# A change to a kernel

A Trainium2 kernel in raw Bass. Each change is traced through the code before it is run; then its result is given, and at the end why.

## The inputs

From the reference program:

~~~python
D_MODEL = 1024
BATCH = 1
SEQ = 256
DEPTH = 2
GRID_W = 64
CTX_LEN = 256
N_MIXERS = 2
N_GDN_LAYERS = (DEPTH + 1) // 2
N_SWA_LAYERS = DEPTH // 2
GDN_HEADS = 8
GDN_DK = D_MODEL // GDN_HEADS
GDN_DV = GDN_DK
GDN_WIDTH = GDN_HEADS * GDN_DK
GDN_CONV = 5
GDN_CHUNK = 64
GDN_IN_WIDTH = 4 * GDN_WIDTH + 4 * GDN_HEADS
SWA_Q_HEADS = 16
SWA_KV_HEADS = 4
SWA_GROUP = SWA_Q_HEADS // SWA_KV_HEADS
SWA_HEAD_DIM = D_MODEL // SWA_Q_HEADS
SWA_Q_WIDTH = SWA_Q_HEADS * SWA_HEAD_DIM
SWA_KV_WIDTH = SWA_KV_HEADS * SWA_HEAD_DIM
WINDOW = 128
ATTN_BLOCK = 128
ROPE_BASE = 10000.0
ROPE_AXIS_DIM = SWA_HEAD_DIM // 2
PEER_HEADS = 8
N_KEYS = 128
N_EXPERTS = N_KEYS * N_KEYS
PEER_TOPK = 16
PEER_D_KEY = 256
PEER_HALF = PEER_D_KEY // 2
PEER_BLOCK = 128
ADA_CHUNKS = 6
RMS_EPS = 1e-6
NEG_INF = -1e30
F32 = jnp.float32
DEPTH_2 = 1
EPS = 1e-6
ROPE_THETA = 10000.0
NEG = -1e30
M_HEADS = 4
M_DQK = 64
M_DV = 128
M_CHUNK = 64
M_CONV = 4
M_QK = M_HEADS * M_DQK
M_V = M_HEADS * M_DV
def setup_inputs(seed=0):
    out = dict(first_inputs(seed))
    for name, value in second_inputs(seed + 1).items():
        if name != "x":
            out[name + "_2"] = value
    return out
def setup_inputs(seed=0):
    import zlib
    import numpy as np
    out = dict(_drawn_inputs(seed))
    spreads = {}
    factors = {'norm1_g': 3.672,
     'gdn_norm_g': 4.63,
     'swa_sinks': 64.0,
     'norm1_w_2': 4.556,
     'm_conv_b_2': 64.0,
     'm_igate_b_2': 64.0,
     'm_out_norm_w_2': 23.82,
     'q_norm_w_2': 8.0,
     'kcmp_norm_w_2': 41.208,
     'kslc_norm_w_2': 22.202,
     'kwin_norm_w_2': 8.0,
     'cmp_k_pe_2': 50.835,
     'cmp_v_pe_2': 36.863,
     'merge_gate_b_2': 22.861,
     'norm2_w_2': 11.156,
     'ffn_conv_b_2': 22.906}
    for name, (base, spread) in spreads.items():
        noise = np.random.default_rng([zlib.crc32(name.encode()), seed]).standard_normal(out[name].shape)
        drawn = base * np.exp(spread * noise) if base else spread * noise
        out[name] = jnp.asarray(drawn.astype(out[name].dtype))
    for name, factor in factors.items():
        out[name] = (out[name] * factor).astype(out[name].dtype)
    return out
~~~

## The kernel

This version passes the check below. Parts that the changes do not touch are left out, as marked.

~~~python
from contextlib import ExitStack
import numpy as np
import concourse.bass as bass
from concourse import mybir
F32 = mybir.dt.float32
F32R = mybir.dt.float32r
U32 = mybir.dt.uint32
ALU = mybir.AluOpType
ACT = mybir.ActivationFunctionType
AX = mybir.AxisListType
MUL, ADD, SUB, MAX = ALU.mult, ALU.add, ALU.subtract, ALU.max
BIG = 1e30
# ... lines 13 to 15 left out
AHEAD = 3
# ... lines 17 to 20 left out
        self.after = {}
# ... lines 22 to 24 left out
    def then_inc(self, signal, event, by=1):
        signal.value += by
        signal.after[event] = signal.value
        if self.ins is not None:
            self.ins.then_inc(signal.handle, by)
# ... lines 30 to 43 left out
    def dma(self, dst, src):
        return Op(self.e.dma_start(dst, src) if self.real else None)
class Vec(Queue):
    def tt(self, out, a, b, op):
        return Op(self.e.tensor_tensor(out, a, b, op) if self.real else None)
    def ts(self, out, a, s1, s2, op0, op1=None):
        if not self.real:
            return Op(None)
        if op1 is None:
            return Op(self.e.tensor_scalar(out, a, s1, s2, op0))
        return Op(self.e.tensor_scalar(out, a, s1, s2, op0, op1))
    def stt(self, out, a, s, b, op0, op1):
        if not self.real:
            return Op(None)
        return Op(self.e.scalar_tensor_tensor(out=out, in0=a, scalar=s, in1=b, op0=op0, op1=op1))
    def cp(self, out, a):
        return Op(self.e.tensor_copy(out, a) if self.real else None)
    def red(self, out, a, op):
        return Op(self.e.tensor_reduce(out, a, AX.X, op) if self.real else None)
# ... lines 63 to 73 left out
    def act(self, out, a, func, bias=0.0, scale=1.0, acc=None):
        if not self.real:
            return Op(None)
        if acc is None:
            return Op(self.e.activation(out, a, func, bias=bias, scale=scale))
        return Op(self.e.activation(out, a, func, bias=bias, scale=scale, accum_out=acc))
    def cp(self, out, a, scale=1.0):
        return Op(self.e.activation(out, a, ACT.Copy, scale=scale) if self.real else None)
class Pe(Queue):
    def mm(self, out, l, r, start, stop, skip=False):
        return Op(self.e.matmul(out, l, r, start=start, stop=stop, skip_group_check=skip) if self.real else None)
    def tr(self, out, a, ident):
        return Op(self.e.transpose(out, a, ident) if self.real else None)
    def mm3(self, out, l, r, start, stop, skip=False):
        self.mm(out, l[0], r[0], start, False, skip=skip)
        self.mm(out, l[0], r[1], False, False, skip=skip)
        return self.mm(out, l[1], r[0], False, stop, skip=skip)
# ... lines 91 to 100 left out
    at, out = 0, {}
# ... lines 102 to 111 left out
CONST, NCONST = columns([("ident", 128), ("ones", 128), ("bones", 128), ("iota", 128)])
GDNC, NGDNC = columns([("negI", 128), ("triF", 128), ("triB", 128), ("U", 128), ("L", 128)]
                      + [(f"m{d}{s}", 128) for d in range(2) for s in range(7)])
SWAC, NSWAC = columns([("perm", 128), ("cos", 256), ("sin", 256), ("mask", 512)])
NSAC, NNSAC = columns([("perm", 128), ("cos", 256), ("sin", 256), ("caus", 256), ("cadd", 30),
# ... lines 117 to 128 stand in the diff
            out.append(((name, j), d[name][c * 128:(c + w) * 128, :].rearrange("(c p) n -> p c n", p=128),
                        w * n, False))
            c += w
    for l in range(2):
        for n in range(12):
            for q in range(4):
                src = d["ada"][l, 256 * q:256 * q + 256, 512 * n:512 * n + 512]
                out.append((("ada", l, n, q), src.rearrange("(c p) n -> p c n", p=128), 1024, False))
# ... lines 137 to 155 stand in the diff
    add("k_w1", 4, whole=True)
    add("v_w1", 4, whole=True)
    add("up_m", 4)
    add("up_n", 4)
    add("w_out2", 8)
    add("ffn_up", 44, order=[(n // 2) + 22 * (n % 2) for n in range(44)])
    add("ffn_dn", 22)
    return out
# ... lines 164 to 169 stand in the diff
        size = 4
        for n in shape[1:]:
            size *= n
        at = self.at
        self.at = (at + size + 31) // 32 * 32
        assert self.at <= self.nc.sbuf_usable_end, (name, self.at)
        stack.callback(self.back, at)
        if name not in self.made:
            self.made[name] = self.nc.alloc_sbuf_tensor_at(name, list(shape), dt, offset=at)
# ... lines 179 to 184 stand in the diff
        self.made = {}
    def __call__(self, name):
        if name not in self.made:
            self.made[name] = Signal(self.nc.alloc_semaphore(name))
# ... lines 189 to 192 left out
def program(nc, d):
    mem = Memory(nc)
    signals = Signals(nc)
    with ExitStack() as ctx:
        bank = [ctx.enter_context(nc.psum_tensor(f"ps{i}", [128, 512], F32)) for i in range(8)]
# ... lines 198 to 201 left out
def issue(nc, d, mem, S, bank, real, ctx):
# ... lines 203 to 207 left out
    alloc = mem.alloc
    def pair(st, name, shape):
        return alloc(st, name + "h", shape, F32R), alloc(st, name + "l", shape, F32R)
    def bc(ap, shape):
        return ap.broadcast_to(shape)
    def v4(ps):
        return ps[:, :].rearrange("p (c t) -> p c t", c=4)
    met = [S("met_pe"), S("met_act"), S("met_dve"), S("met_pool")]
    def meet(tag):
        for e, s in zip((pe, act, dve, pool), met):
            e.drain().then_inc(s, tag)
        for e in (pe, act, dve, pool):
            for s in met:
                e.wait_ge(s, tag)
    XT = alloc(ctx, "XT", [128, 8, 512])
# ... lines 223 to 228 left out
    hi = alloc(ctx, "hi", [128, AHEAD, 1024], F32R)
# ... lines 230 to 236 left out
    ident, ones, bones, iota = cc("ident"), cc("ones"), cc("bones"), cc("iota")
    s_in = S("inputs_loaded")
    s_eps = S("eps_set")
    act.dma(small[:, :], d["small"]).then_inc(s_in, "small", 16)
    act.dma(cst[:, :], d["cst"]).then_inc(s_in, "cst", 16)
    act.dma(XT[:, :, :], d["xT"]).then_inc(s_in, "x", 16)
# ... lines 243 to 247 left out
    stream = plan(d)
    at = {t[0]: i for i, t in enumerate(stream)}
# ... lines 250 to 253 left out
    s_hi, s_lo_dve, s_lo_pool, s_used = S("hi_ready"), S("lo_ready_dve"), S("lo_ready_pool"), S("tile_used")
    def slot(i):
        return i % (RING + MORE) if i < DEEP else i % RING
    before, pair_of, pair_before = {}, {}, {}
    inside, n_pairs, in_pair = {}, 0, {}
    for i, (_, _, _, whole) in enumerate(stream):
        before[i] = inside.get(slot(i))
        inside[slot(i)] = i
        if not whole:
            k = n_pairs % AHEAD
            n_pairs += 1
            pair_of[i], pair_before[i] = k, in_pair.get(k)
            in_pair[k] = i
# ... lines 267 to 273 stand in the diff
            if j is not None:
                if j in release:
                    sp.wait_ge(*release[j])
                elif whole(j):
                    sp.wait_ge(s_used, j)
                else:
                    sp.wait_ge(lo_signal(j), j)
            dst = slots[slot(i)][:, 0:w]
            if len(src.shape) == 3:
                dst = dst.rearrange("p (a b) -> p a b", a=src.shape[1])
            sp.dma(dst, src).then_inc(arrived[slot(i)], i, 16)
    release = {}
    split = {"hi": 0, "lo": 0}
    def hi_to(i):
        while split["hi"] <= min(i, len(stream) - 1):
# ... lines 289 to 294 left out
            if pair_before[t] is not None:
                act.wait_ge(s_used, pair_before[t])
            act.cp(hi[:, k, 0:w], slots[slot(t)][:, 0:w]).then_inc(s_hi, t)
    def lo_to(i):
        while split["lo"] <= min(i, len(stream) - 1):
# ... lines 300 to 306 left out
            e.tt(lo[:, k, 0:w], slots[slot(t)][:, 0:w], hi[:, k, 0:w].bitcast(F32), SUB).then_inc(lo_signal(t), t)
    def tile(i):
        pe.wait_ge(lo_signal(i), i)
        return hi[:, pair_of[i], :], lo[:, pair_of[i], :]
    def proj_pe(tiles, h, a, z, ps, free):
        for n, i in enumerate(tiles):
            w = tile(i)
            free(n)
            for c in range(8):
                cs = slice(c * 128, (c + 1) * 128)
# ... lines 317 to 320 left out
    def down_pe(tiles, rhs, banks):
        for n, i in enumerate(tiles):
            w = tile(i)
            r = rhs(n)
            for m in range(8):
                cs = slice(m * 128, (m + 1) * 128)
# ... lines 327 to 329 left out
    def tok_pe(name, n, steps, h, tiles, ps, free):
        c = 0
        for j, w in enumerate(steps):
# ... lines 333 to 337 left out
            for q in range(w):
                ws = (x[0][:, q * n:(q + 1) * n], x[1][:, q * n:(q + 1) * n])
                for tt in tiles:
                    ts = slice(tt * 128, (tt + 1) * 128)
# ... lines 342 to 366 left out
            def tensor():
                for c in range(8):
                    pe.wait_ge(s_sq, (name, c))
                    pe.mm(bank[b][:, 0:w], ones, sq[c % 2][:, :], c == 0, c == 7).then_inc(s_sum, (name, c))
# ... lines 371 to 464 left out
    def mods(l, q, j):
        return gsc[:, l, q, :, j], mod[:, l, 24 * q:24 * q + 8, j], mod[:, l, 24 * q + 16:24 * q + 24, j]
    def residual(banks, w, a, gate, tag):
        s_res = S("residual")
        per = 512 // w
# ... lines 470 to 584 left out
    def gdn_norms(st, name, srcs, scales, then=None, finish=()):
# ... lines 586 to 631 left out
        s_mm, s_copy, s_vec, s_mask = S("head_mm"), S("head_copied"), S("head_vec"), S("head_masked")
# ... lines 633 to 889 left out
    def gdn_out(O, zT):
        s_oh, s_ol, s_add = S("gdn_out_hi"), S("gdn_out_lo"), S("gdn_added")
        first = at[("gdn_out", 0)]
        with ExitStack() as st:
            OP = pair(st, "h_o", [128, 8, 512])
            def gated(n):
                dve.wait_ge(S("gdn_norm_inverse"), ("h_n", n))
                dve.stt(O[:, n, :], O[:, n, :], sm("gng")[:, 0:1], zT[:, n, :], MUL, MUL).then_inc(s_ol, ("gated", n))
                if n:
                    low(n - 1)
            def low(n):
                dve.wait_ge(s_oh, n)
                dve.tt(OP[1][:, n, :], O[:, n, :], OP[0][:, n, :].bitcast(F32), SUB).then_inc(s_ol, n)
            def round_():
                for n in range(8):
                    act.wait_ge(s_ol, ("gated", n))
# ... lines 906 to 909 left out
            def tensor():
                def free(n):
                    if n >= 4:
                        pe.wait_ge(s_add, n - 4)
                for n in proj_pe([first + n for n in range(8)], OP, 0, 512, lambda n: bank[n % 4], free):
                    pass
            def scalar():
                hi_to(first + 7 + AHEAD - 1)
            def vector():
                for n in range(8):
                    lo_to(first + n + AHEAD - 1)
                    ps = bank[n % 4]
                    dve.wait_ge(s_used, first + n)
                    dve.stt(XT[:, n, 0:256], ps[:, 0:256], g0[:, n:n + 1], XT[:, n, 0:256], MUL, ADD)
                    dve.stt(XT[:, n, 256:512], ps[:, 256:512], g1[:, n:n + 1], XT[:, n, 256:512], MUL, ADD).then_inc(s_add, n)
            tensor()
# ... lines 926 to 1055 stand in the diff
                dve.wait_ge(s_pick, (name, "bits", q))
# ... lines 1057 to 1235 stand in the diff
        first = at[("swa_in", 0)]
        out = at[("swa_out", 0)]
        W = 5
        with ExitStack() as st:
            h = pair(st, "s_h", [128, 8, 512])
# ... lines 1241 to 1245 left out
            act.dma(c_[:, :], d["swac"]).then_inc(s_load, 0, 16)
# ... lines 1247 to 1257 left out
            stt = alloc(st, "s_st", [128, 16, 6, 2])
# ... lines 1259 to 1261 left out
            def projected():
                def swap(n):
# ... lines 1264 to 1266 left out
                    src = qr[:, n, :] if n < 8 else kr[:, n - 8, 0:256]
                    pe.mm(bank[4 + n % 2][:, 0:256], sk("perm"), src, True, True).then_inc(s_sin, n)
                def free(n):
# ... lines 1270 to 1476 left out
        first = at[("w_in2", 0)]
        pad = [alloc(st, f"b_pad{i}", [128, 259]) for i in range(2)]
        acc = [alloc(st, f"b_acc{i}", [128, 256]) for i in range(2)]
        def tensor():
            for n in proj_pe([first + n for n in range(32)], h, 0, 256, lambda n: bank[n % 4],
                             lambda n: pe.wait_ge(s_out, n - 4) if n >= 4 else None):
                pass
            tok_pe("w_mv", 512, [2, 2, 2, 2], h, range(2), lambda tt: bank[4 + tt], lambda tt: None)
            tok_pe("w_tok", 288, [3, 3, 2], h, range(2), lambda tt: bank[6 + tt], lambda tt: None)
# ... lines 1486 to 1542 left out
        s_vec, s_act, s_mm = S("memory_vec"), S("memory_act"), S("memory_mm")
# ... lines 1544 to 1677 left out
        s_sq, s_mm, s_vec = S("heads_square"), S("heads_mm"), S("heads_vec")
# ... lines 1679 to 1724 left out
        s_load, s_vec, s_hid, s_mm = S("compress_loaded"), S("compress_vec"), S("compress_hidden"), S("compress_mm")
# ... lines 1726 to 1785 left out
        s_qk, s_vec, s_act = S("sparse_mm"), S("sparse_vec"), S("sparse_act")
# ... lines 1787 to 1928 left out
        def scalar():
            hi_to(up_n[3] + AHEAD - 1)
            act.wait_ge(s_y, "y")
            act.cp(yp[0][:, :, :], y[:, :, :]).then_inc(s_yh, 0)
            hi_to(out[7] + AHEAD - 1)
# ... lines 1934 to 1953 left out
    def mlp():
        s_pad, s_conv, s_gelu = S("mlp_padded"), S("mlp_conv"), S("mlp_gelu")
        s_prod, s_high, s_out = S("mlp_product"), S("mlp_hi"), S("output_stored")
        up = [at[("ffn_up", (n // 2) + 22 * (n % 2))] for n in range(44)]
        dn = [at[("ffn_dn", n)] for n in range(22)]
        with ExitStack() as st:
# ... lines 1960 to 1995 left out
            def gelu(n):
                act.wait_ge(s_conv, n)
                if n >= 3:
                    act.wait_ge(s_prod, n - 3)
                act.act(gl[n % 3][:, :], acc[n % 3][:, :], ACT.Gelu, bias=sm("fcb")[:, n:n + 1]).then_inc(s_gelu, n)
# ... lines 2001 to 2003 left out
            def vector():
# ... lines 2005 to 2007 left out
                def product(n):
                    dve.wait_ge(s_used, up[2 * n + 1])
                    dve.wait_ge(s_gelu, n)
                    dve.tt(pr[n % 3][:, :], bank[(2 * n + 1) % 8][:, 0:256], gl[n % 3][:, :], MUL).then_inc(s_prod, n)
                def low(n):
                    dve.wait_ge(s_high, n)
                    dve.tt(av[1][:, n, :], pr[n % 3][:, :], av[0][:, n, :].bitcast(F32), SUB).then_inc(s_prod, ("low", n))
                for n in range(22):
# ... lines 2016 to 2018 left out
                    if n >= 3:
                        dve.wait_ge(s_gelu, n - 3)
                    dve.ts(a[:, :], p[:, 0:256], cw[:, 3 * n:3 * n + 1], None, MUL).then_inc(s_conv, (n, 0))
                    for q in range(1, 3):
                        dve.wait_ge(s_conv, (n, q - 1))
                        dve.stt(a[:, :], p[:, q:q + 256], cw[:, 3 * n + q:3 * n + q + 1], a[:, :], MUL,
                                ADD).then_inc(s_conv, (n, q) if q < 2 else n)
# ... lines 2026 to 2035 left out
                dve.wait_ge(s_used, dn[21])
# ... lines 2037 to 2040 left out
            sp_store = S("residual")
            sync()
            sp.wait_ge(sp_store, "mlp")
# ... lines 2044 to 2053 stand in the diff
    f = np.float32
    part, free = i[:, None], i[None, :]
    cst = {"ident": np.eye(128), "ones": np.ones((128, 128)), "bones": (part // 64 == free // 64) * 1.0,
           "iota": np.tile(i, (128, 1)) * 1.0}
    gd = {"negI": -np.eye(128), "triF": (part <= free) * 1.0, "triB": (part >= free) * 1.0,
# ... lines 2059 to 2098 left out
def layout(x):
# ... lines 2100 to 2102 left out
    def up(w):
        n = w.shape[-1] // 128
        return w.reshape(8, 128, n, 128).transpose(2, 1, 0, 3).reshape(n, 128, 1024)
# ... lines 2106 to 2128 left out
    xt = np.concatenate([a["x"][0], a["ctx"][0]], 0).T.reshape(8, 128, 512).transpose(1, 0, 2)
# ... lines 2130 to 2172 left out
~~~

## The check

Each version is built for the chip and then run in the instruction-level simulator with its race detector on. The run must end, and the outputs must be finite and agree with the reference within bounds. A version can fail by a data race, a semaphore race, a deadlock, NaN or inf, wrong values, a read of memory that it has not written, or a refusal by the build. The simulator fills memory that was never written with NaN and refuses most reads of bytes that still belong to an earlier tile.

## Change 1, to the kernel above

~~~diff
--- before.py
+++ after.py
@@ -117,12 +117,12 @@
                        ("cmul", 30), ("triF", 128)])
 def plan(d):
     out = []
-    def add(name, n, lead=(), order=None, whole=False, tag=()):
+    def add(name, n, lead=(), order=None, whole=False):
         for i in order or range(n):
             src = d[name]
             for j in lead:
                 src = src[j]
-            out.append(((name, *lead, *tag, i), src[i], 1024, whole))
+            out.append(((name, *lead, i), src[i], 1024, whole))
     def tok(name, n, steps):
         c = 0
         for j, w in enumerate(steps):
@@ -137,19 +137,15 @@
     add("gdn_in", 32)
     out.append((("gdn_ab",), d["gdn_ab"].rearrange("(c p) n -> p c n", p=128), 256, True))
     add("gdn_out", 8)
-    def peer(l, j):
-        add("wq", 16, (l,), tag=(j,))
-        out.append((("u", l, j, 0), d["u"][l, 0], 1024, False))
-        for i in range(128):
-            if i < 127:
-                out.append((("u", l, j, i + 1), d["u"][l, i + 1], 1024, False))
-            out.append((("v", l, j, i), d["v"][l, i], 1024, False))
-    peer(0, 0)
-    peer(0, 1)
+    def peer(l):
+        add("wq", 16, (l,))
+        add("u", 128, (l,))
+        add("v", 128, (l,))
+    peer(0)
     add("swa_in", 10)
     tok("swa_v", 256, [4, 4])
     add("swa_out", 8)
-    peer(1, 0)
+    peer(1)
     add("w_in2", 32)
     tok("w_mv", 512, [2, 2, 2, 2])
     tok("w_tok", 288, [3, 3, 2])
@@ -164,6 +160,7 @@
 class Memory:
     def __init__(self, nc):
         self.nc = nc
+        self.scratch = {}
         self.at = (nc.sbuf_base + 63) // 64 * 64
         self.made = {}
     def alloc(self, stack, name, shape, dt=F32):
@@ -179,6 +176,10 @@
         return self.made[name]
     def back(self, at):
         self.at = at
+    def hbm(self, name, shape):
+        if name not in self.scratch:
+            self.scratch[name] = self.nc.dram_tensor(name, shape, F32, kind="Internal").ap()
+        return self.scratch[name]
 class Signals:
     def __init__(self, nc):
         self.nc = nc
@@ -267,7 +268,7 @@
     def whole(i):
         return stream[i][3]
     def lo_signal(i):
-        return s_lo_pool if stream[i][0][0] == "wq" else s_lo_dve
+        return s_lo_pool if stream[i][0][0] in ("wq", "u") else s_lo_dve
     def sync():
         for i, (_, src, w, _) in enumerate(stream):
             j = before[i]
@@ -926,130 +927,229 @@
             scalar()
             vector()
             meet("gdn_out")
-    def peer(l, j, name):
-        a = 256 * j
-        scale, shift, gate = mods(l, 1, j)
-        s_keys = S("keys_loaded")
+    def peer(l, a, z, name):
+        w = z - a
+        nt = w // 128
+        halves = [(b, b + 256, mods(l, 1, b // 256)) for b in range(a, z, 256)]
+        A = mem.hbm(f"{name}A", (16, 128, 8, w))
+        G = mem.hbm(f"{name}G", (w // 32, 128, 128, 32))
         with ExitStack() as st:
-            h = pair(st, f"{name}h", [128, 8, 256])
-            GT = alloc(st, f"{name}G", [128, 256, 128])
-            keys = GT[:, 0:16, :].rearrange("p a b -> p (a b)")
-            act.dma(keys, d["keys"][l]).then_inc(s_keys, name, 16)
-            modulated(name, h, a, a + 256, [(a, a + 256, scale, shift)], 7)
+            h = pair(st, f"{name}h", [128, 8, w])
+            ga = [alloc(st, f"{name}ga{i}", [128, w]) for i in range(3)]
+            av = [pair(st, f"{name}av{i}", [128, w]) for i in range(2)]
             with ExitStack() as s1:
-                I1, I2, GA = (alloc(s1, f"{name}i{i}", [128, 256]) for i in range(3))
-                peer_route(l, j, name, h, GT, keys, I1, I2, GA)
-                peer_gates(name, GT, I1, I2, GA)
-            peer_experts(l, j, name, h, GT, gate)
-    def peer_route(l, j, name, h, GT, keys, I1, I2, GA):
+                R = alloc(s1, f"{name}R", [128, 7 * 2048 + 2320 * nt])
+            Ag = [alloc(st, f"{name}Ag{i}", [128, 8, w]) for i in range(2)]
+            Gg = [alloc(st, f"{name}Gg{i}", [128, w // 32, 8, 32]) for i in range(2)]
+            act.dma(R[:, 8192:10240], d["keys"][l]).then_inc(S("keys_loaded"), name, 16)
+            modulated(name, h, a, z, [(b, e, m[0], m[1]) for b, e, m in halves], 7)
+            groups = peer_groups(name, A, G, Ag, Gg)
+            peer_up(l, nt, name, h, A, G, R, ga, groups)
+            peer_down(l, nt, name, Ag, Gg, av, halves, groups)
+    def peer_groups(name, A, G, Ag, Gg):
+        s_ag = [S("act_loaded0"), S("act_loaded1")]
+        s_gg = [S("gates_loaded0"), S("gates_loaded1")]
+        def load(k):
+            act.dma(Ag[k % 2][:, :, :], A[k]).then_inc(s_ag[k % 2], (name, k), 16)
+            act.dma(Gg[k % 2][:, :, :, :], G[:, :, 8 * k:8 * k + 8, :].rearrange("b p i t -> p b i t")).then_inc(
+                s_gg[k % 2], (name, k), 16)
+        return load
+    def peer_up(l, nt, name, h, A, G, R, ga, groups):
         s_keys, s_q, s_score, s_top = S("keys_loaded"), S("query_copied"), S("score_sum"), S("routed")
         s_pick, s_exp, s_turn = S("picked"), S("gate_exp"), S("route_turned")
-        Gf = GT[:, :, :].rearrange("p a b -> p (a b)")
-        used = [2048]
+        s_both, s_mm, s_put = S("gate_columns"), S("gates_product"), S("gates_put")
+        s_gelu, s_iota = S("expert_gelu"), S("iota_copied")
+        s_spill = [S(f"act_spilled{i}") for i in range(3)]
+        s_stage = [S(f"gates_stored{i}") for i in range(2)]
+        w = 128 * nt
+        used = [0]
         def scr(n):
-            a = used[0]
+            at_ = used[0]
             used[0] += n
-            return Gf[:, a:a + n]
-        Sc = scr(4096).rearrange("p (t n k) -> p t n k", t=2, n=16)
-        Sr = scr(4096).rearrange("p (t n k) -> p t n k", t=2, n=16)
-        qs = [scr(256) for _ in range(3)]
-        v = scr(512).rearrange("p (t n k) -> p t n k", t=2, n=16)
-        ix = scr(512).rearrange("p (t n k) -> p t n k", t=2, n=16)
-        ixf = scr(512).rearrange("p (t n k) -> p t n k", t=2, n=16)
-        cand = scr(4096).rearrange("p (t h c) -> p t h c", t=2, h=8)
-        cr = scr(4096).rearrange("p (t h c) -> p t h c", t=2, h=8)
-        tv = scr(256).rearrange("p (t h k) -> p t h k", t=2, h=8)
-        ti = scr(256).rearrange("p (t h k) -> p t h k", t=2, h=8)
-        ab = scr(256)
-        ap = [scr(256).rearrange("p (t h k) -> p t h k", t=2, h=8) for _ in range(2)]
-        eqs = [scr(2048).rearrange("p (h k a) -> p h k a", h=8, k=16) for _ in range(4)]
-        sel = [scr(256).rearrange("p (t h k) -> p t h k", t=2, h=8) for _ in range(2)]
-        ssum = scr(16).rearrange("p (t h) -> p t h", t=2)
-        top = scr(16)
+            return R[:, at_:at_ + n]
+        first = scr(8192)
+        Sc = first[:, 0:2048 * nt].rearrange("p (t n k) -> p t n k", t=nt, n=16)
+        eqs = [first[:, 2048 * i:2048 * i + 2048].rearrange("p (h k a) -> p h k a", h=8, k=16) for i in range(4)]
+        one = [first[:, 1024 * i:1024 * i + 1024].rearrange("p (a t i) -> p a t i", a=2, t=4) for i in range(3)]
+        then = scr(6144 + 128 * nt * 2)
+        stage = [first[:, 4096:8192].rearrange("p (i t) -> p i t", t=32),
+                 then[:, 0:4096].rearrange("p (i t) -> p i t", t=32)]
+        keys = then[:, 0:2048]
+        qs = [then[:, 2048 + w * i:2048 + w * i + w] for i in range(3)]
+        Sr = then[:, 3584:4608].rearrange("p (t n k) -> p t n k", t=4, n=2)
+        cand = then[:, 4608:5632].rearrange("p (t c) -> p t c", t=4)
+        cr = then[:, 5632:5632 + 256 * nt].rearrange("p (t c) -> p t c", t=nt)
+        v = scr(256 * nt).rearrange("p (t n k) -> p t n k", t=nt, n=16)
+        ix = scr(256 * nt).rearrange("p (t n k) -> p t n k", t=nt, n=16)
+        ixf = scr(256 * nt).rearrange("p (t n k) -> p t n k", t=nt, n=16)
+        tv = scr(128 * nt).rearrange("p (t h k) -> p t h k", t=nt, h=8)
+        ti = scr(128 * nt).rearrange("p (t h k) -> p t h k", t=nt, h=8)
+        ab = scr(128 * nt)
+        ap = [scr(128 * nt).rearrange("p (t h k) -> p t h k", t=nt, h=8) for _ in range(2)]
+        sel = [scr(128 * nt).rearrange("p (t h k) -> p t h k", t=nt, h=8) for _ in range(2)]
+        I1, I2, GA = scr(w), scr(w), scr(w)
+        ssum = scr(8 * nt).rearrange("p (t h) -> p t h", t=nt)
+        top = scr(8 * nt)
         ixu = ix.bitcast(U32)
         tiu = ti.bitcast(U32)
         abu = ab.bitcast(U32)
         tvf = tv.rearrange("p t h k -> p (t h) k")
         sf = ssum.rearrange("p t h -> p (t h)")
-        first = at[("wq", l, j, 0)]
+        wq = [at[("wq", l, i)] for i in range(16)]
+        u = [at[("u", l, i)] for i in range(128)]
         turned = ((sel[0], I1), (sel[1], I2), (tv, GA))
+        i_ps = bank[3][:, 0:128]
+        turn_at = 56 if nt == 4 else 50
+        many = {i: (3 if nt == 4 else 1) for i in range(turn_at + 2, 128)}
+        behind, n_groups = {}, w // 4
+        for i in range(turn_at + 2, 128):
+            done = sum(len(x) for x in behind.values())
+            behind[i] = list(range(done, min(done + many[i], n_groups)))
+        last = max(i for i in behind if behind[i])
+        assert sum(len(x) for x in behind.values()) == n_groups
+        fetch = min(last + 4, 126)
         def tensor():
             pe.wait_ge(s_keys, name)
             def match(n):
                 pe.wait_ge(s_q, (name, n))
                 if n >= 2:
                     pe.wait_ge(s_q, (name, "score", n - 2))
-                for tt in range(2):
-                    op = pe.mm(bank[2 + n % 2][:, tt * 128:(tt + 1) * 128], qs[n % 3][:, tt * 128:(tt + 1) * 128],
+                for tt in range(nt):
+                    op = pe.mm(bank[6 + n % 2][:, tt * 128:(tt + 1) * 128], qs[n % 3][:, tt * 128:(tt + 1) * 128],
                                keys[:, n * 128:(n + 1) * 128], True, True)
                 op.then_inc(s_score, (name, n))
             def free(n):
                 if n >= 2:
                     pe.wait_ge(s_q, (name, n - 2))
-            for n in proj_pe([first + n for n in range(16)], h, 0, 256, lambda n: bank[n % 2], free):
+            for n in proj_pe(wq, h, 0, w, lambda n: bank[4 + n % 2], free):
                 if n:
                     match(n - 1)
             match(15)
-            pe.wait_ge(s_pick, (name, "sel", 3))
-            for i, (src, dst) in enumerate(turned):
-                for t in range(2):
-                    op = pe.tr(bank[4 + i][:, t * 128:(t + 1) * 128], src[:, t].rearrange("p h k -> p (h k)"), ident)
-                op.then_inc(s_turn, (name, i))
+            def gates(g):
+                pe.wait_ge(s_both, (name, g))
+                if g >= 3:
+                    pe.wait_ge(s_put, (name, g - 3))
+                for t in range(4):
+                    op = pe.mm(bank[g % 3][:, t * 128:(t + 1) * 128], one[g % 3][:, 0, t], one[g % 3][:, 1, t], True, True)
+                op.then_inc(s_mm, (name, g))
+            for i in range(128):
+                x = tile(u[i])
+                ps = bank[4 + i % 4]
+                if i < 2:
+                    pe.wait_ge(s_q, (name, 14 + i))
+                elif i < 4:
+                    pe.wait_ge(s_q, (name, "score", 12 + i))
+                else:
+                    pe.wait_ge(s_gelu, (name, i - 4))
+                for c in range(8):
+                    cs = slice(c * 128, (c + 1) * 128)
+                    op = pe.mm3(ps[:, 0:w], (x[0][:, cs], x[1][:, cs]), (h[0][:, c, :], h[1][:, c, :]), c == 0, c == 7)
+                op.then_inc(s_used, u[i])
+                if i == turn_at:
+                    pe.wait_ge(s_pick, (name, "gate"))
+                    for q, (src, dst) in enumerate(turned):
+                        for t in range(nt):
+                            op = pe.tr(bank[q][:, t * 128:(t + 1) * 128], src[:, t].rearrange("p h k -> p (h k)"), ident)
+                        op.then_inc(s_turn, (name, q))
+                for g in behind.get(i, ()):
+                    if g == 0:
+                        pe.wait_ge(s_pick, (name, "turned", 2))
+                    gates(g)
         def scalar():
+            act.cp(i_ps, iota).then_inc(s_iota, name)
+            def scored(n):
+                act.wait_ge(s_score, (name, n))
+                act.cp(Sc[:, :, n, :], bank[6 + n % 2][:, 0:w].rearrange("p (t k) -> p t k", t=nt)).then_inc(
+                    s_q, (name, "score", n))
+            def put(g):
+                b = g // 8
+                act.wait_ge(s_mm, (name, g))
+                if g % 8 == 0 and b >= 2:
+                    act.wait_ge(s_stage[b % 2], (name, b - 2))
+                t = 4 * (g % 8)
+                act.cp(stage[b % 2][:, :, t:t + 4].rearrange("p i t -> p t i"), v4(bank[g % 3])).then_inc(s_put, (name, g))
+            def store(g):
+                if g % 8 == 7:
+                    b = g // 8
+                    act.wait_ge(s_put, (name, g))
+                    act.dma(G[b], stage[b % 2]).then_inc(s_stage[b % 2], (name, b), 16)
+            def spill(i):
+                act.wait_ge(s_gelu, (name, i))
+                act.dma(A[i // 8][:, i % 8, :], ga[i % 3][:, :]).then_inc(s_spill[i % 3], (name, i), 16)
             for n in range(16):
-                hi_to(first + n + AHEAD - 1)
-                act.wait_ge(s_used, first + n)
+                hi_to(wq[n] + AHEAD - 1)
+                act.wait_ge(s_used, wq[n])
                 if n >= 3:
                     act.wait_ge(s_score, (name, n - 3))
-                act.cp(qs[n % 3], bank[n % 2][:, 0:256]).then_inc(s_q, (name, n))
+                act.cp(qs[n % 3], bank[4 + n % 2][:, 0:w]).then_inc(s_q, (name, n))
                 if n:
                     scored(n - 1)
             scored(15)
-            act.wait_ge(s_pick, (name, "shifted"))
-            act.act(tvf, tvf, ACT.Exp).then_inc(s_exp, name)
-        def scored(n):
-            act.wait_ge(s_score, (name, n))
-            act.cp(Sc[:, :, n, :], bank[2 + n % 2][:, 0:256].rearrange("p (t k) -> p t k", t=2)).then_inc(s_q, (name, "score", n))
+            for i in range(128):
+                hi_to(u[i] + AHEAD - 1)
+                if i:
+                    spill(i - 1)
+                act.wait_ge(s_used, u[i])
+                if i >= 3:
+                    act.wait_ge(s_spill[i % 3], (name, i - 3))
+                act.act(ga[i % 3][:, :], bank[4 + i % 4][:, 0:w], ACT.Gelu).then_inc(s_gelu, (name, i))
+                if i == 40 // (5 - nt):
+                    act.wait_ge(s_pick, (name, "shifted"))
+                    act.act(tvf, tvf, ACT.Exp).then_inc(s_exp, name)
+                for g in behind.get(i - 1, ()):
+                    store(g)
+                for g in behind.get(i, ()):
+                    put(g)
+                if i == fetch:
+                    for b in range(w // 32 - 2, w // 32):
+                        act.wait_ge(s_stage[b % 2], (name, b))
+                    for j in range(13, 16):
+                        act.wait_ge(s_spill[j % 3], (name, j))
+                    groups(0)
+                    groups(1)
+            spill(127)
+            for j in range(125, 128):
+                act.wait_ge(s_spill[j % 3], (name, j))
         w8 = (slice(0, 8), slice(8, 16))
-        def topk(tag, groups, val, idx, src, rep):
-            for s in groups:
+        def topk(tag, sets, val, idx, src, rep):
+            for s in sets:
                 op = dve.max8(val(s, 0), src(s))
             op.then_inc(s_top, (*tag, "max"))
             dve.wait_ge(s_top, (*tag, "max"))
-            for s in groups:
+            for s in sets:
                 dve.index8(idx(s, 0), val(s, 0), src(s))
                 op = dve.drop8(rep(s), val(s, 0), src(s))
             op.then_inc(s_top, (*tag, "dropped"))
             dve.wait_ge(s_top, (*tag, "dropped"))
-            for s in groups:
+            for s in sets:
                 op = dve.max8(val(s, 1), rep(s))
             op.then_inc(s_top, (*tag, "next"))
             dve.wait_ge(s_top, (*tag, "next"))
-            for s in groups:
+            for s in sets:
                 op = dve.index8(idx(s, 1), val(s, 1), rep(s))
             op.then_inc(s_top, tag)
             dve.wait_ge(s_top, tag)
         def vector():
-            for n in range(16):
-                lo_to(first + n + AHEAD - 1)
-                if n % 2 == 0:
-                    continue
-                hh = n // 2
-                dve.wait_ge(s_q, (name, "score", n))
-                topk((name, "keys", hh), [(t, m) for t in range(2) for m in (n - 1, n)],
-                     lambda s, k: v[:, s[0], s[1], w8[k]], lambda s, k: ixu[:, s[0], s[1], w8[k]],
-                     lambda s: Sc[:, s[0], s[1], :], lambda s: Sr[:, s[0], s[1], :])
-                for t in range(2):
-                    op = dve.tt(cand[:, t, hh].rearrange("p (a b) -> p a b", a=16),
-                                bc(v[:, t, n - 1, :].unsqueeze(2), (128, 16, 16)),
-                                bc(v[:, t, n, :].unsqueeze(1), (128, 16, 16)), ADD)
+            for hh in range(8):
+                n = 2 * hh
+                dve.wait_ge(s_q, (name, "score", n + 1))
+                topk((name, "keys", hh), [(t, m) for t in range(nt) for m in range(2)],
+                     lambda s, k: v[:, s[0], n + s[1], w8[k]], lambda s, k: ixu[:, s[0], n + s[1], w8[k]],
+                     lambda s: Sc[:, s[0], n + s[1], :], lambda s: Sr[:, s[0], s[1], :])
+                for t in range(nt):
+                    op = dve.tt(cand[:, t].rearrange("p (a b) -> p a b", a=16),
+                                bc(v[:, t, n, :].unsqueeze(2), (128, 16, 16)),
+                                bc(v[:, t, n + 1, :].unsqueeze(1), (128, 16, 16)), ADD)
                 op.then_inc(s_top, (name, "cand", hh))
                 dve.wait_ge(s_top, (name, "cand", hh))
-                topk((name, "pairs", hh), [(t, hh) for t in range(2)],
+                topk((name, "pairs", hh), [(t, hh) for t in range(nt)],
                      lambda s, k: tv[:, s[0], s[1], w8[k]], lambda s, k: tiu[:, s[0], s[1], w8[k]],
-                     lambda s: cand[:, s[0], s[1], :], lambda s: cr[:, s[0], s[1], :])
+                     lambda s: cand[:, s[0], :], lambda s: cr[:, s[0], :])
+            dve.cp(top, tv[:, :, :, 0].rearrange("p t h -> p (t h)")).then_inc(s_pick, (name, "top"))
             dve.cp(ixf, ixu).then_inc(s_pick, (name, "ixf"))
             pos = tiu.rearrange("p t h k -> p (t h k)")
+            dve.wait_ge(s_pick, (name, "top"))
+            dve.tt(tvf, tvf, bc(top.unsqueeze(2), (128, 8 * nt, 16)), SUB).then_inc(s_pick, (name, "shifted"))
             for q, (val, op_) in enumerate(((4, ALU.logical_shift_right), (15, ALU.bitwise_and))):
                 dve.wait_ge(s_pick, (name, "ixf") if q == 0 else (name, "part", 0))
                 dve.ts(abu, pos, val, None, op_).then_inc(s_pick, (name, "bits", q))
@@ -1057,179 +1157,119 @@
                 dve.cp(ap[q].rearrange("p t h k -> p (t h k)"), abu).then_inc(s_pick, (name, "part", q))
             dve.wait_ge(s_pick, (name, "part", 1))
             i16 = iota[:, 0:16].unsqueeze(1)
-            for t in range(2):
-                for q in range(2):
-                    eq = eqs[2 * t + q]
-                    dve.tt(eq.rearrange("p h k a -> p (h k) a"),
-                           bc(ap[q][:, t].rearrange("p h k -> p (h k)").unsqueeze(2), (128, 128, 16)),
-                           bc(i16, (128, 128, 16)), ALU.is_equal).then_inc(s_pick, (name, "eq", 2 * t + q))
-            dve.wait_ge(s_pick, (name, "eq", 3))
-            eq = eqs[3]
-            dve.tt(eq, eq, bc(ixf[:, 1, 1:16:2, :].unsqueeze(2), (128, 8, 16, 16)), MUL).then_inc(s_pick, (name, "times", 3))
-            dve.cp(top, tv[:, :, :, 0].rearrange("p t h -> p (t h)")).then_inc(s_pick, (name, "top"))
-            dve.wait_ge(s_pick, (name, "top"))
-            dve.tt(tvf, tvf, bc(top.unsqueeze(2), (128, 16, 16)), SUB).then_inc(s_pick, (name, "shifted"))
+            units = [(t, q) for t in range(nt) for q in range(2)]
+            def equal(j):
+                t, q = units[j]
+                if j >= 4:
+                    dve.wait_ge(s_pick, (name, "sel", j - 4))
+                dve.tt(eqs[j % 4].rearrange("p h k a -> p (h k) a"),
+                       bc(ap[q][:, t].rearrange("p h k -> p (h k)").unsqueeze(2), (128, 128, 16)),
+                       bc(i16, (128, 128, 16)), ALU.is_equal).then_inc(s_pick, (name, "eq", j))
+            def times(j):
+                t, q = units[j]
+                dve.wait_ge(s_pick, (name, "eq", j))
+                dve.tt(eqs[j % 4], eqs[j % 4], bc(ixf[:, t, q:16:2, :].unsqueeze(2), (128, 8, 16, 16)), MUL).then_inc(
+                    s_pick, (name, "times", j))
+            def add(j):
+                t, q = units[j]
+                dve.wait_ge(s_pick, (name, "times", j))
+                dve.red(sel[q][:, t].rearrange("p h k -> p (h k)"),
+                        eqs[j % 4].rearrange("p h k a -> p (h k) a"), ADD).then_inc(s_pick, (name, "sel", j))
+            for j in range(2 * nt + 2):
+                if j < 2 * nt:
+                    equal(j)
+                if 1 <= j < 2 * nt + 1:
+                    times(j - 1)
+                if j >= 2:
+                    add(j - 2)
             dve.wait_ge(s_exp, name)
             dve.red(sf, tvf, ADD).then_inc(s_pick, (name, "sum"))
             dve.wait_ge(s_pick, (name, "sum"))
             dve.rcp(sf, sf).then_inc(s_pick, (name, "inverse"))
             dve.wait_ge(s_pick, (name, "inverse"))
-            dve.tt(tvf, tvf, bc(sf.unsqueeze(2), (128, 16, 16)), MUL).then_inc(s_pick, (name, "gate"))
-            s_times = S("picked_times")
-            for t in range(2):
-                for q in range(2):
-                    if 2 * t + q < 3:
-                        dve.wait_ge(s_times, (name, 2 * t + q))
-                    else:
-                        dve.wait_ge(s_pick, (name, "times", 3))
-                    dve.red(sel[q][:, t].rearrange("p h k -> p (h k)"),
-                            eqs[2 * t + q].rearrange("p h k a -> p (h k) a"), ADD).then_inc(s_pick, (name, "sel", 2 * t + q))
+            dve.tt(tvf, tvf, bc(sf.unsqueeze(2), (128, 8 * nt, 16)), MUL).then_inc(s_pick, (name, "gate"))
             for i, (src, dst) in enumerate(turned):
                 dve.wait_ge(s_turn, (name, i))
-                dve.cp(dst[:, :], bank[4 + i][:, 0:256]).then_inc(s_pick, (name, "turned", i))
-        def spread():
-            s_times = S("picked_times")
-            for t in range(2):
-                for q in range(2):
-                    if (t, q) == (1, 1):
-                        continue
-                    eq = eqs[2 * t + q]
-                    pool.wait_ge(s_pick, (name, "eq", 2 * t + q))
-                    pool.tt(eq, eq, bc(ixf[:, t, q:16:2, :].unsqueeze(2), (128, 8, 16, 16)), MUL).then_inc(s_times, (name, 2 * t + q))
+                dve.cp(dst, bank[i][:, 0:w]).then_inc(s_pick, (name, "turned", i))
+            four = (128, 4, 128)
+            dve.wait_ge(s_iota, name)
+            dve.wait_ge(s_pick, (name, "turned", 2))
+            for g in range(w // 4):
+                o = one[g % 3]
+                if g >= 3:
+                    dve.wait_ge(s_mm, (name, g - 3))
+                dve.tt(o[:, 0], bc(i_ps.unsqueeze(1), four), bc(I2[:, 4 * g:4 * g + 4].unsqueeze(2), four), ALU.is_equal)
+                for t in range(4):
+                    n = 4 * g + t
+                    op = dve.ts(o[:, 1, t], iota, I1[:, n:n + 1], GA[:, n:n + 1], ALU.is_equal, MUL)
+                op.then_inc(s_both, (name, g))
+        def low():
+            for n in range(16):
+                lo_to(wq[n] + AHEAD - 1)
+            for i in range(128):
+                lo_to(min(u[i] + AHEAD - 1, u[127]))
+        tensor()
+        scalar()
+        low()
+        vector()
+    def peer_down(l, nt, name, Ag, Gg, av, halves, groups):
+        s_act = S("expert_act")
+        s_ag = [S("act_loaded0"), S("act_loaded1")]
+        s_gg = [S("gates_loaded0"), S("gates_loaded1")]
+        w = 128 * nt
+        per = 512 // w
+        v = [at[("v", l, i)] for i in range(128)]
+        def acc(m):
+            return bank[m // per][:, (m % per) * w:(m % per + 1) * w]
+        def tensor():
+            for i in range(128):
+                x = tile(v[i])
+                pe.wait_ge(s_act, (name, i))
+                r = (av[i % 2][0][:, :], av[i % 2][1][:, :])
+                for m in range(8):
+                    if i == 0 and 4 <= m // per:
+                        pe.wait_ge(S("expert_gelu"), (name, 120 + m // per))
+                    cs = slice(m * 128, (m + 1) * 128)
+                    op = pe.mm3(acc(m), (x[0][:, cs], x[1][:, cs]), r, i == 0 and m % per == 0, i == 127, skip=True)
+                op.then_inc(s_used, v[i])
+        def scalar():
+            for i in range(128):
+                hi_to(v[i] + AHEAD - 1)
+                k = i // 8
+                if i % 8 == 1 and 1 <= k < 15:
+                    act.wait_ge(s_act, (name, "gated", 8 * k - 1))
+                    groups(k + 1)
+        def vector():
+            def weigh(i):
+                k = i // 8
+                if i % 8 == 0:
+                    dve.wait_ge(s_ag[k % 2], (name, k))
+                    dve.wait_ge(s_gg[k % 2], (name, k))
+                x = Ag[k % 2][:, i % 8, :]
+                xt = x.rearrange("p (b t) -> p b t", t=32)
+                dve.tt(xt, xt, Gg[k % 2][:, :, i % 8, :], MUL).then_inc(s_act, (name, "gated", i))
+                if i >= 2:
+                    dve.wait_ge(s_used, v[i - 2])
+                dve.wait_ge(s_act, (name, "gated", i))
+                p = av[i % 2]
+                dve.cp(p[0][:, :], x).then_inc(s_act, (name, "hi", i))
+                dve.wait_ge(s_act, (name, "hi", i))
+                dve.tt(p[1][:, :], x, p[0][:, :].bitcast(F32), SUB).then_inc(s_act, (name, i))
+            lo_to(v[0])
+            weigh(0)
+            for i in range(128):
+                if i < 127:
+                    weigh(i + 1)
+                lo_to(v[i] + AHEAD - 1)
+            dve.wait_ge(s_used, v[127])
+            for m in range(8):
+                for b, e, (_, _, gate) in halves:
+                    c = b - halves[0][0]
+                    dve.stt(XT[:, m, b:e], acc(m)[:, c:c + 256], gate[:, m:m + 1], XT[:, m, b:e], MUL, ADD)
         tensor()
         scalar()
         vector()
-        spread()
-        meet(("route", name))
-    def peer_gates(name, GT, I1, I2, GA):
-        s_first, s_both, s_gated = S("gate_rows"), S("gate_columns"), S("gates_weighted")
-        s_mm, s_put = S("gates_product"), S("gates_put")
-        Gf = GT[:, :, :].rearrange("p a b -> p (a b)")
-        wide = [Gf[:, 29696 + 1024 * i:29696 + 1024 * (i + 1)].rearrange("p (a t i) -> p a t i", a=2, t=4)
-                for i in range(3)]
-        four = (128, 4, 128)
-        with ExitStack() as st:
-            oh = [alloc(st, f"{name}oh{i}", [128, 2, 128]) for i in range(3)]
-            def tensor():
-                for g in range(58):
-                    pe.wait_ge(s_both, (name, g))
-                    pe.wait_ge(s_gated, (name, g))
-                    if g >= 8:
-                        pe.wait_ge(s_put, (name, g - 8))
-                    o = wide[g % 3]
-                    for t in range(4):
-                        op = pe.mm(bank[g % 8][:, t * 128:(t + 1) * 128], o[:, 0, t], o[:, 1, t], True, True)
-                    op.then_inc(s_mm, (name, g))
-                for g in range(58, 64):
-                    pe.wait_ge(s_put, (name, g - 8))
-                    for t in range(4):
-                        n = 4 * (g - 58) + t
-                        pe.wait_ge(s_both, (name, "one", n))
-                        o = oh[n % 3]
-                        pe.mm(bank[g % 8][:, t * 128:(t + 1) * 128], o[:, 0, :], o[:, 1, :], True,
-                              True).then_inc(s_mm, (name, g) if t == 3 else (name, "one", n))
-            def scalar():
-                for g in range(64):
-                    act.wait_ge(s_mm, (name, g))
-                    if g == 58:
-                        act.wait_ge(s_mm, (name, 57))
-                    act.cp(GT[:, 4 * g:4 * g + 4, :], v4(bank[g % 8])).then_inc(s_put, (name, g))
-            def vector():
-                it = bc(iota.unsqueeze(1), four)
-                for g in range(58):
-                    o = wide[g % 3]
-                    if g >= 3:
-                        dve.wait_ge(s_mm, (name, g - 3))
-                    t = slice(4 * g, 4 * g + 4)
-                    dve.tt(o[:, 1], it, bc(I1[:, t].unsqueeze(2), four), ALU.is_equal).then_inc(s_first, (name, g))
-                    dve.tt(o[:, 0], it, bc(I2[:, t].unsqueeze(2), four), ALU.is_equal).then_inc(s_both, (name, g))
-                for n in range(24):
-                    t = 232 + n
-                    o = oh[n % 3]
-                    if n >= 3:
-                        m = n - 3
-                        dve.wait_ge(s_mm, (name, 58 + m // 4) if m % 4 == 3 else (name, "one", m))
-                    dve.ts(o[:, 0, :], iota, I2[:, t:t + 1], None, ALU.is_equal)
-                    dve.ts(o[:, 1, :], iota, I1[:, t:t + 1], GA[:, t:t + 1], ALU.is_equal, MUL).then_inc(s_both, (name, "one", n))
-            def weight():
-                for g in range(58):
-                    o = wide[g % 3]
-                    pool.wait_ge(s_first, (name, g))
-                    pool.tt(o[:, 1], o[:, 1], bc(GA[:, 4 * g:4 * g + 4].unsqueeze(2), four), MUL).then_inc(s_gated, (name, g))
-            tensor()
-            scalar()
-            vector()
-            weight()
-            meet(("gates", name))
-    def peer_experts(l, j, name, h, GT, gate):
-        s_gelu, s_act = S("expert_gelu"), S("expert_act")
-        with ExitStack() as st:
-            ga = [alloc(st, f"{name}ga{i}", [128, 256]) for i in range(2)]
-            av = [pair(st, f"{name}av{i}", [128, 256]) for i in range(2)]
-            acc = bank[0:4]
-            u = [at[("u", l, j, i)] for i in range(128)]
-            v = [at[("v", l, j, i)] for i in range(128)]
-            def tensor():
-                def up(i):
-                    w = tile(u[i])
-                    ps = bank[4 + i % 4]
-                    if i >= 4:
-                        pe.wait_ge(s_gelu, (name, i - 4))
-                    for c in range(8):
-                        cs = slice(c * 128, (c + 1) * 128)
-                        op = pe.mm3(ps[:, 0:256], (w[0][:, cs], w[1][:, cs]), (h[0][:, c, :], h[1][:, c, :]),
-                                    c == 0, c == 7)
-                    op.then_inc(s_used, u[i])
-                def down(i):
-                    w = tile(v[i])
-                    pe.wait_ge(s_act, (name, i))
-                    r = (av[i % 2][0][:, :], av[i % 2][1][:, :])
-                    for m in range(8):
-                        cs = slice(m * 128, (m + 1) * 128)
-                        op = pe.mm3(acc[m // 2][:, (m % 2) * 256:(m % 2 + 1) * 256], (w[0][:, cs], w[1][:, cs]), r,
-                                    i == 0 and m % 2 == 0, i == 127, skip=True)
-                    op.then_inc(s_used, v[i])
-                up(0)
-                for i in range(128):
-                    if i < 127:
-                        up(i + 1)
-                    down(i)
-            def scalar():
-                def gelu(i):
-                    hi_to(u[i] + AHEAD - 1)
-                    act.wait_ge(s_used, u[i])
-                    if i >= 2:
-                        act.wait_ge(s_act, (name, i - 2))
-                    act.act(ga[i % 2][:, :], bank[4 + i % 4][:, 0:256], ACT.Gelu).then_inc(s_gelu, (name, i))
-                gelu(0)
-                for i in range(128):
-                    if i < 127:
-                        gelu(i + 1)
-                    hi_to(v[i] + AHEAD - 1)
-            def vector():
-                def weigh(i):
-                    lo_to(u[i] + AHEAD - 1)
-                    x = ga[i % 2]
-                    dve.wait_ge(s_gelu, (name, i))
-                    dve.tt(x[:, :], x[:, :], GT[:, :, i], MUL).then_inc(s_act, (name, "gated", i))
-                    if i >= 2:
-                        dve.wait_ge(s_used, v[i - 2])
-                    dve.wait_ge(s_act, (name, "gated", i))
-                    a = av[i % 2]
-                    dve.cp(a[0][:, :], x[:, :]).then_inc(s_act, (name, "hi", i))
-                    dve.wait_ge(s_act, (name, "hi", i))
-                    dve.tt(a[1][:, :], x[:, :], a[0][:, :].bitcast(F32), SUB).then_inc(s_act, (name, i))
-                weigh(0)
-                for i in range(128):
-                    if i < 127:
-                        weigh(i + 1)
-                    lo_to(v[i] + AHEAD - 1)
-                dve.wait_ge(s_used, v[127])
-                residual(acc, 256, 256 * j, gate, name)
-            tensor()
-            scalar()
-            vector()
-            meet(("experts", name))
+        meet(("experts", name))
     def swa():
         s_load, s_raw, s_rot, s_sin = S("swa_constants"), S("swa_copied"), S("swa_rotated"), S("swa_swapped")
         s_qk, s_vec, s_exp, s_add = S("swa_mm"), S("swa_vec"), S("swa_act"), S("swa_added")
@@ -2044,10 +2084,9 @@
             sp.dma(d["out"], XT[:, :, 0:256]).then_inc(s_out, 0, 16)
             sp.wait_ge(s_out, 0)
     gdn()
-    peer(0, 0, "pa")
-    peer(0, 1, "pb")
+    peer(0, 0, 512, "pa")
     swa()
-    peer(1, 0, "pc")
+    peer(1, 0, 256, "pc")
     hybrid()
 def constants():
     i = np.arange(128)
~~~

### Trace

1. Hunks in order.
 - `plan`: `tag` is dropped. `peer(l)` streams 16 `wq`, then 128 `u`, then 128 `v`. Keys become `("u", l, i)`, and layer 0 is streamed once instead of twice.
 - `Memory.hbm`: cached Internal DRAM tensors.
 - `lo_signal`: `u` moves to `s_lo_pool`.
 - `peer`: w is 512 or 256. Buffers are h, ga, av, R, and Ag/Gg laid over R. DRAM scratch is A and G.
 - `peer_up`: banks 4-7 for projection, scores and up; banks 0-2 for turns and gates; bank 3 for `i_ps`.
 - `peer_down`: accumulators in `bank[m // per]`.
 - Calls: `peer(0, 0, 512, "pa")` and `peer(1, 0, 256, "pc")`.

2. Stream keys. `add("u", 128, (l,))` makes `("u", l, i)`, and `u = [at[("u", l, i)]...]` matches; `wq` and `v` match too. Lines 13 to 15, which presumably set `DEEP`, are left out and unchanged, so they cannot be judged.

3. Size of R. The `scr` calls take 8192, 6144+256nt, 768nt (v, ix, ixf), 896nt (tv, ti, ab, two ap, two sel), 384nt and 16nt. The sum is 14336+2320nt, exactly R. At nt=4 that is 94464 bytes; h 32768, ga 6144 and av 8192 bring it to 141568. The old GT, h, I1/I2/GA and oh came to 153600, so this peak shrinks. The `modulated` scratch now starts above 47104 + 65536 = 112640 bytes, against 147456 before, leaving 34 KiB for its wider rows. Its allocations are left out.

4. Is the scratch inside R safe? Ag and Gg reuse R's start. At nt=4 they cover floats 0..16384, and `modulated` allocates above that. The key load goes to 8192:10240, clear of it. The peer's PE waits only on `s_keys` and on its weight tile before reading h, in the old code as in the new, so the handover of h has to lie in `modulated`'s left-out lines. `ix` (from float 16384) is first written after score 1, which needs the whole of h.

5. Sub-regions at nt=4. Sc is 0..8192. keys, qs, Sr, cand and cr are then[0:2048], [2048:3584], [3584:4608], [4608:5632] and [5632:6656], inside 7168. eqs share Sc: does `equal(0)` destroy scores still needed? It follows the last topk, whose `dve.wait_ge(s_top, tag)` ends the reads. `one` (0..3072) is written after `turned 2`, behind every `sel`. stage[0] (4096..8192) and stage[1] (8192..12288, over keys, qs and part of Sr) are written only by `put`, behind `s_mm`, hence `s_both` and all routing.

6. Projection and scores. Projection n uses bank 4+n%2 and frees on s_q n-2. Scores use 6+n%2 and free on score n-2. u[0] and u[1] wait on s_q 14 and 15; u[2] and u[3] wait on score 14 and 15. u[4] onward waits gelu i-4. All match their banks.

7. Routing. Sr is indexed by `s[1]` in {0,1} while v and Sc use `n + s[1]`. Every stage of topk ends in a wait, so reusing Sr and cand per hh is ordered. Units run 0..7 at nt=4; `equal(4)` waits `sel 0` before overwriting eqs[0]. At the last unit, j=7, equal(7), times(6) and add(5) run; the two extra trips finish times(7), add(6), add(7). `ixf` is ordered by the q=0 wait. Exp waits `shifted`, and the sum waits `s_exp`.

8. Gates. At i=56 PE waits `gate`, whose count includes every `sel`, and turns into banks 0-2 with four 128-column blocks. gates(0) waits `turned 2`. `dve.tt(o[:, 0], bc(i_ps...), bc(I2...))` has one PSUM input, which the PSUM page permits; i_ps is written by `act.cp(i_ps, iota)` and waited through `s_iota`. For group g, tokens are 4g..4g+3: stage b=g//8, t=4(g%8). Output partition is I2 and column I1, matching row p of expert tile i.

9. Does this pipeline deadlock? nt=4: i=58 has groups 0-2, i=59 has 3-5. gates(3) waits put(0), which ACT makes at i=58 after u[58] completes; PE had issued u[58] before its gates. ACT at i=58 has already made hi for u[60]. The last groups, 126 and 127, fall at i=100. put(16) waits on store 0, issued at i=61, two trips before its i=63. At nt=2 groups run at 52..115, one a trip. ACT waits `shifted` at i=40 or i=13, while DVE routing needs only scores. PE's wait for `gate` comes later than that Exp. No cycle.

10. Low parts. DVE no longer calls `lo_to` in `peer_up`; `low()` covers wq and u up to u[127], and `peer_down` begins with `lo_to(v[0])`. The line choosing `e` in `lo_to` is left out, though wq already ran under `s_lo_pool`. PE and SP both wait through `lo_signal`. For v, i=0 gives v[1] and v[2], i=1 gives v[3] after used v[0]; weigh(i+1) waits v[i-1], whose low part came three trips earlier.

11. Spills. ga[i%3] is rewritten only after spill i-3, and spill i is issued after that wait, so one transfer per semaphore is in flight. Stage semaphores are likewise waited before the next `put` into that buffer. This meets the DMA page's one-semaphore-per-slot warning in the Trainium skill.

12. First fetch: trip 104 or 119. The last store is issued at 101 or 116; both final stage waits plus spills 13-15 cover all of G and A[0], A[1]. Ag0 covers `one`, whose matmuls ended before `put`; Ag1 and Gg0 cover the stages, already stored; Gg1 covers 12288..16384, dead routing data including v. I1, I2 and GA lie above. At nt=2 all four sit within 0..8192.

13. Later fetches. `groups(k + 1)` waits only `("gated", 8k-1)`, yet `dve.cp(p[0], x)` and the subtraction still read that Ag buffer afterwards. Can the DMA overtake them? At i=8k+1, `hi_to(v[i] + AHEAD - 1)` reaches v[8k+3], whose `act.wait_ge(s_used, pair_before[t])` names v[8k]. PE used v[8k] only after `s_act (name, 8k)`, a count above that of (name, 8k-1). Both reads are therefore done. Groups 2..15 also follow spills 125-127.

14. Layout of the reload. G[b] is [p, i, 32]; the rearranged slice gives Gg [p, b, 8, 32]. xt splits w into b blocks of 32, the same tokens. Destination partitions remain dim 0.

15. Down. At nt=4 bank m is written at i=0. Banks 4-7 wait gelu 124-127, the right readers. Banks 0-2 follow the final puts through the fetch and `s_ag`; bank 3's DVE reads precede `s_act`. Start is set per bank, and at nt=2 only for even m, so the second group's clear bits overwrite. Final adds pick columns 0 and 256 with the matching gate, after used v[127], then meet.

16. Forecast: no fault is found. The riskiest access is the reload of Ag during its last reads, closed by the `pair_before` wait in `hi_to`. What stays open are the unseen engine choice in `lo_to`, the unseen `modulated` scratch and `DEEP`. A pass is expected.

Verdict before the run: it passes the check (chance of passing: 84 in 100).

### Result

The version failed with a data race.

~~~text
RaceCondition: Single-core race (core 0)
WRITE(pcsq0_196) without proper synchronization with prior op WRITE(pcR_191) that updates keys_loaded to 32, but this WRITE only waited on keys_loaded >= 16. The prior op is SDMA packets on HWDGE queue of Activation (qActDynamicHW) engines 0,1,2,3,4,5,6,7,8,9,10,11,12,13,14,15 (#182 on engine 0).
Prior Instruction I-22154 : ACT DMACopy wait:S[met_pool]>=13 out=[dt.float32@pcR_191_set+8192:[[18976, 128], [1, 2048]]] in=[dt.float32@in_keys_set+262144:[[2048, 128], [1, 2048]]] queue=qActDynamicHW mode=Copy oob_is_err=True cce_op=AluOpType.bypass single_packet=False ant_dge_precooked=True  update:S[keys_loaded]+=16
Current Instruction I-22155 : ACT Activation out=[dt.float32@pcsq0_196_set:[[256, 128], [1, 256]]] in=[dt.float32@XT_49_set:[[4096, 128], [1, 256]], 0, 1, 0] func=ActivationFunctionType.Square  update:S[norm_square]++1
~~~

## Trying a fix

In the second call of `peer`, the key load into `pcR` columns 8192:10240 (its increment makes `keys_loaded` 32) is still unordered against a Square activation that writes `pcsq0_196`; that activation has seen only the first call's 16. Ag and Gg hold 32·w floats per partition: 16384 at w=512, but only 8192 at w=256. `s1` has closed by then, so the tile stack resumes at R's float 8192 and the scratch of `modulated` lands on the keys. Step 4 checked nt=4 alone. The change's fixed offset in `act.dma(R[:, 8192:10240], ...)` set it off. Waiting for the keys first would let the scratch overwrite them, so the bytes must be kept apart. At nt=2, holding R's remaining 14336 + 4640 - 8192 = 10784 floats during `modulated` does that; the call at nt=4 already clears the keys.

~~~diff
--- before.py
+++ after.py
@@ -943,5 +943,8 @@
             Gg = [alloc(st, f"{name}Gg{i}", [128, w // 32, 8, 32]) for i in range(2)]
             act.dma(R[:, 8192:10240], d["keys"][l]).then_inc(S("keys_loaded"), name, 16)
-            modulated(name, h, a, z, [(b, e, m[0], m[1]) for b, e, m in halves], 7)
+            with ExitStack() as s2:
+                if nt == 2:
+                    alloc(s2, f"{name}K", [128, 7 * 2048 + 2320 * nt - 32 * w])
+                modulated(name, h, a, z, [(b, e, m[0], m[1]) for b, e, m in halves], 7)
             groups = peer_groups(name, A, G, Ag, Gg)
             peer_up(l, nt, name, h, A, G, R, ga, groups)
~~~

The scratch of the second call now begins after R, so no write of `modulated` can meet the key load. Space: h, ga and av take 23552 bytes and R 75904, so scratch starts at 99456 bytes past the common base; the old kernel started the same 256-wide scratch at 147456. The first call is unchanged. The held tile is never accessed. What remains is a second fault in the later nt=2 phases, which the stopped run may not have reached. Chance of passing: 85 in 100.

The patched version passed the check.

The run confirms that distinct bytes for the keys and the scratch end the race; the patched version was not run on a chip. The patch cures the fault by placement, adds no wait, and keeps the key load ahead of `modulated`. It gives up 43136 bytes per partition in the second call while `modulated` runs. At nt=4 the allocation is unchanged. No other printed place needs the same mend. Issuing the key load behind the last use of the scratch in `modulated` would also have ended the race, so keeping the bytes apart is one cure and not, as the try has it, the only one.

## Why change 1 failed

The DMA page of the Trainium skill says that only the full count of its semaphore shows that all of a DMA's data has landed. Another write to the same bytes that is ordered neither before the DMA nor behind its completion races with it, and data still to be read must not be overwritten even then. Before the change, the keys lay in `GT`, which was still allocated while `modulated` ran. A chip is exposed too: a DMA landing early loses key bytes to the scratch, and one landing mid-way can corrupt a square before it is read.

The trace in hindsight. Step 4 failed: "At nt=4 they cover floats 0..16384, and `modulated` allocates above that. The key load goes to 8192:10240, clear of it." It worked out only the nt=4 call and took the fixed columns as clear for both. Step 12 even states "At nt=2 all four sit within 0..8192", but used it only for the late fetch, never for the load that precedes `modulated`.

Given scratch in `modulated`, whose allocations are left out but which the trace itself assumed, the printed code was enough: the shapes of `Ag` and `Gg`, the closing of `s1`, the call with 256, and the order of `act.dma(R[:, 8192:10240], ...)` before `modulated(...)`. Step 3 likewise gave the scratch's start for nt=4 alone. Step 16 then named the `Ag` reload as the riskiest access, which was the wrong place; the patched version passed with that reload untouched.

To carry over. When a buffer outlives its allocation scope and fixed offsets into it are filled by an early DMA, compute where later allocations begin for every call's width, the narrowest included, and compare them with those offsets.
